# Final RMS norm: the output scaling spread over the scalar, GpSimd and vector engines

A Trainium2 kernel in raw Bass, reviewed for correctness before it was run.

## The reference

~~~python
import jax, jax.numpy as jnp
from jax import lax
import numpy as np
D_MODEL = 1024
BATCH = 1
SEQ = 128
DEPTH = 1
DEC_BATCH = 1
DEC_SEQ = 512
PAST_LEN = 256
GRID_W = 64
D_CONV = 512
CONV_K = 31
D_MLSTM = 512
N_HEADS = 4
HEAD_DIM = D_MLSTM // N_HEADS
CHUNK = 64
N_GROUPS = 4
EXPERTS_PER_GROUP = 4
N_EXPERTS = N_GROUPS * EXPERTS_PER_GROUP
TOP_K_IN_GROUP = 2
D_EXPERT = 256
N_ADA = 6
EPS = 1e-6
N_IN = 2 * D_CONV + 4 * D_MLSTM + 4 * N_HEADS + 2 * D_MODEL
kernel_name = 'hybrid_conv_mlstm_hmoe_diffusion_step'
def _in_splits():
    s0 = D_CONV
    s1 = 2 * D_CONV
    s2 = s1 + D_MLSTM
    s3 = s2 + D_MLSTM
    s4 = s3 + D_MLSTM
    s5 = s4 + D_MLSTM
    s6 = s5 + 4 * N_HEADS
    s7 = s6 + D_MODEL
    return [s0, s1, s2, s3, s4, s5, s6, s7]
def rms_norm(x, g):
    x32 = x.astype(jnp.float32)
    y = x32 * lax.rsqrt(jnp.mean(x32 * x32, axis=-1, keepdims=True) + EPS)
    return (y * g.astype(jnp.float32)).astype(x.dtype)
def layer_norm(x, g, b):
    x32 = x.astype(jnp.float32)
    mu = jnp.mean(x32, axis=-1, keepdims=True)
    xc = x32 - mu
    y = xc * lax.rsqrt(jnp.mean(xc * xc, axis=-1, keepdims=True) + EPS)
    return (y * g.astype(jnp.float32) + b.astype(jnp.float32)).astype(x.dtype)
def depthwise_conv(u, w, b, grid_w):
    B, T, C = u.shape
    if grid_w is not None:
        rows = T // grid_w
        u = u.reshape(B * rows, grid_w, C)
    y = lax.conv_general_dilated(
        u, w[:, None, :].astype(u.dtype), window_strides=(1,),
        padding=[(CONV_K // 2, CONV_K // 2)],
        dimension_numbers=('NWC', 'WIO', 'NWC'), feature_group_count=C)
    return (y + b.astype(y.dtype)).reshape(B, T, C)
def mlstm_dir(q, k, v, i_pre, f_pre, C0, n0, m0):
    B, H, T, Dh = q.shape
    nc = T // CHUNK
    q = q.astype(jnp.float32) * (HEAD_DIM ** -0.5)
    k = k.astype(jnp.float32)
    v = v.astype(jnp.float32)
    li = i_pre.astype(jnp.float32)
    lf = jax.nn.log_sigmoid(f_pre.astype(jnp.float32))
    def chunks(a):
        return jnp.moveaxis(a.reshape(a.shape[:2] + (nc, CHUNK) + a.shape[3:]), 2, 0)
    causal = jnp.tril(jnp.ones((CHUNK, CHUNK), dtype=bool))
    def step(carry, xs):
        C, n, m = carry
        qc, kc, vc, ic, lfc = xs
        bcum = jnp.cumsum(lfc, axis=-1)
        dmat = bcum[..., :, None] - bcum[..., None, :] + ic[..., None, :]
        dmat = jnp.where(causal, dmat, -jnp.inf)
        m_inter = bcum + m[..., None]
        m_t = jnp.maximum(m_inter, jnp.max(dmat, axis=-1))
        w_intra = jnp.exp(dmat - m_t[..., None])
        w_inter = jnp.exp(m_inter - m_t)
        s = jnp.einsum('bhtd,bhsd->bhts', qc, kc) * w_intra
        num = jnp.einsum('bhts,bhsd->bhtd', s, vc) + w_inter[..., None] * jnp.einsum('bhtd,bhde->bhte', qc, C)
        den = jnp.sum(s, axis=-1) + w_inter * jnp.einsum('bhtd,bhd->bht', qc, n)
        h = num / jnp.maximum(jnp.abs(den), jnp.exp(-m_t))[..., None]
        b_last = bcum[..., -1]
        g = b_last[..., None] - bcum + ic
        m_new = jnp.maximum(b_last + m, jnp.max(g, axis=-1))
        wk = jnp.exp(g - m_new[..., None])
        decay = jnp.exp(b_last + m - m_new)
        C_new = decay[..., None, None] * C + jnp.einsum('bhs,bhsd,bhse->bhde', wk, kc, vc)
        n_new = decay[..., None] * n + jnp.einsum('bhs,bhsd->bhd', wk, kc)
        return (C_new, n_new, m_new), h
    init = (C0.astype(jnp.float32), n0.astype(jnp.float32), m0.astype(jnp.float32))
    (C, n, m), h = lax.scan(step, init, (chunks(q), chunks(k), chunks(v), chunks(li), chunks(lf)))
    h = jnp.moveaxis(h, 0, 2).reshape(B, H, T, Dh)
    return h, (C, n, m)
def bi_mlstm(q, k, v, ig, fg, C0, n0, m0):
    hf, (Cf, nf, mf) = mlstm_dir(q, k, v, ig[:, 0], fg[:, 0], C0[:, 0], n0[:, 0], m0[:, 0])
    flip = lambda a: jnp.flip(a, axis=2)
    hb, (Cb, nb, mb) = mlstm_dir(flip(q), flip(k), flip(v), flip(ig[:, 1]), flip(fg[:, 1]),
                                 C0[:, 1], n0[:, 1], m0[:, 1])
    h = hf + flip(hb)
    return h, (jnp.stack([Cf, Cb], axis=1), jnp.stack([nf, nb], axis=1), jnp.stack([mf, mb], axis=1))
def hier_moe(h, p):
    B, T, D = h.shape
    x = h.reshape(B * T, D)
    gl = (x @ p['w_rg']).astype(jnp.float32) + p['b_rg'].astype(jnp.float32)
    gp = jax.nn.softmax(gl, axis=-1)
    gp_sel, gsel = lax.top_k(gp, 1)
    el = (x @ p['w_re']).astype(jnp.float32) + p['b_re'].astype(jnp.float32)
    el = el.reshape(-1, N_GROUPS, EXPERTS_PER_GROUP)
    el_sel = jnp.take_along_axis(el, gsel[:, :, None], axis=1)[:, 0]
    ep = jax.nn.softmax(el_sel, axis=-1)
    topv, topi = lax.top_k(ep, TOP_K_IN_GROUP)
    topv = topv / jnp.sum(topv, axis=-1, keepdims=True)
    weights = gp_sel * topv
    idx = gsel * EXPERTS_PER_GROUP + topi
    combine = jnp.einsum('nk,nke->ne', weights, jax.nn.one_hot(idx, N_EXPERTS, dtype=jnp.float32))
    combine = combine.astype(h.dtype)
    g = jnp.einsum('nd,edf->nef', x, p['w_e_gate'])
    u = jnp.einsum('nd,edf->nef', x, p['w_e_up'])
    act = jax.nn.silu(g) * u * combine[:, :, None]
    out = jnp.einsum('nef,efd->nd', act, p['w_e_down'])
    return out.reshape(B, T, D)
def trunk_layer(x, mod, C0, n0, m0, grid_w, p):
    B, T, _ = x.shape
    shift1, scale1, gate1, shift2, scale2, gate2 = (mod[:, i, None, :] for i in range(N_ADA))
    h = rms_norm(x, p['norm1_g']) * (1 + scale1) + shift1
    z = h @ p['w_in'] + p['b_in']
    a, ga, q, k, v, o, g_if, g_ma, g_mb = jnp.split(z, _in_splits(), axis=-1)
    u = a * jax.nn.sigmoid(ga)
    u = depthwise_conv(u, p['w_dw'], p['b_dw'], grid_w)
    u = jax.nn.silu(layer_norm(u, p['conv_ln_g'], p['conv_ln_b']))
    br_a = u @ p['w_conv_out']
    to_heads = lambda t: t.reshape(B, T, N_HEADS, HEAD_DIM).transpose(0, 2, 1, 3)
    g_if = (g_if.reshape(B, T, 2, 2, N_HEADS) + p['b_gates']).transpose(0, 2, 3, 4, 1)
    hm, st = bi_mlstm(to_heads(q), to_heads(k), to_heads(v), g_if[:, :, 0], g_if[:, :, 1], C0, n0, m0)
    hm = hm * lax.rsqrt(jnp.mean(hm * hm, axis=-1, keepdims=True) + EPS)
    hm = hm.transpose(0, 2, 1, 3).reshape(B, T, D_MLSTM) * p['mlstm_hn_g'].astype(jnp.float32)
    hm = (jax.nn.sigmoid(o.astype(jnp.float32)) * hm).astype(x.dtype)
    br_b = hm @ p['w_mlstm_out']
    mixed = (jax.nn.sigmoid(g_ma) * br_a + jax.nn.sigmoid(g_mb) * br_b) @ p['w_o']
    x = x + gate1 * mixed
    h2 = rms_norm(x, p['norm2_g']) * (1 + scale2) + shift2
    x = x + gate2 * hier_moe(h2, p)
    return x, st
def setup_inputs(seed: int = 0) -> dict:
    key = jax.random.key(seed)
    ks = jax.random.split(key, 32)
    nrm = lambda k, shape, s: jax.random.normal(k, shape, jnp.float32) * s
    D = D_MODEL
    f_bias = jnp.linspace(3.0, 6.0, N_HEADS, dtype=jnp.float32)
    gate_sel = jnp.array([0.0, 1.0], jnp.float32)[None, None, :, None]
    b_gates = nrm(ks[12], (DEPTH, 2, 2, N_HEADS), 0.1) + gate_sel * f_bias
    return {
        'x_prompt': nrm(ks[0], (BATCH, SEQ, D), 1.0),
        'x_sample': nrm(ks[1], (DEC_BATCH, DEC_SEQ, D), 1.0),
        'state_C': nrm(ks[2], (DEC_BATCH, DEPTH, 2, N_HEADS, HEAD_DIM, HEAD_DIM), 0.3),
        'state_n': nrm(ks[3], (DEC_BATCH, DEPTH, 2, N_HEADS, HEAD_DIM), 0.3),
        'state_m': nrm(ks[4], (DEC_BATCH, DEPTH, 2, N_HEADS), 0.5),
        'c': nrm(ks[5], (DEC_BATCH, D), 1.0),
        'c_ctx': nrm(ks[6], (D,), 1.0),
        'norm1_g': 1.0 + nrm(ks[7], (DEPTH, D), 0.05),
        'w_ada': nrm(ks[8], (DEPTH, D, N_ADA * D), 0.5 * D ** -0.5),
        'b_ada': nrm(ks[9], (DEPTH, N_ADA * D), 0.02),
        'w_in': nrm(ks[10], (DEPTH, D, N_IN), D ** -0.5),
        'b_in': nrm(ks[11], (DEPTH, N_IN), 0.02),
        'b_gates': b_gates,
        'w_dw': nrm(ks[13], (DEPTH, CONV_K, D_CONV), CONV_K ** -0.5),
        'b_dw': nrm(ks[14], (DEPTH, D_CONV), 0.02),
        'conv_ln_g': 1.0 + nrm(ks[15], (DEPTH, D_CONV), 0.05),
        'conv_ln_b': nrm(ks[16], (DEPTH, D_CONV), 0.02),
        'w_conv_out': nrm(ks[17], (DEPTH, D_CONV, D), D_CONV ** -0.5),
        'mlstm_hn_g': 1.0 + nrm(ks[18], (DEPTH, D_MLSTM), 0.05),
        'w_mlstm_out': nrm(ks[19], (DEPTH, D_MLSTM, D), D_MLSTM ** -0.5),
        'w_o': nrm(ks[20], (DEPTH, D, D), D ** -0.5),
        'norm2_g': 1.0 + nrm(ks[21], (DEPTH, D), 0.05),
        'w_rg': nrm(ks[22], (DEPTH, D, N_GROUPS), D ** -0.5),
        'b_rg': nrm(ks[23], (DEPTH, N_GROUPS), 0.01),
        'w_re': nrm(ks[24], (DEPTH, D, N_EXPERTS), D ** -0.5),
        'b_re': nrm(ks[25], (DEPTH, N_EXPERTS), 0.01),
        'w_e_gate': nrm(ks[26], (DEPTH, N_EXPERTS, D, D_EXPERT), D ** -0.5),
        'w_e_up': nrm(ks[27], (DEPTH, N_EXPERTS, D, D_EXPERT), D ** -0.5),
        'w_e_down': nrm(ks[28], (DEPTH, N_EXPERTS, D_EXPERT, D), D_EXPERT ** -0.5),
        'norm_final_g': 1.0 + nrm(ks[29], (D,), 0.05),
    }
def reference(x_prompt, x_sample, state_C, state_n, state_m, c, c_ctx, norm1_g, w_ada, b_ada,
              w_in, b_in, b_gates, w_dw, b_dw, conv_ln_g, conv_ln_b, w_conv_out, mlstm_hn_g,
              w_mlstm_out, w_o, norm2_g, w_rg, b_rg, w_re, b_re, w_e_gate, w_e_up, w_e_down,
              norm_final_g):
    B = x_prompt.shape[0]
    zC = jnp.zeros((B, 2, N_HEADS, HEAD_DIM, HEAD_DIM), jnp.float32)
    zn = jnp.zeros((B, 2, N_HEADS, HEAD_DIM), jnp.float32)
    zm = jnp.zeros((B, 2, N_HEADS), jnp.float32)
    xp, xs = x_prompt, x_sample
    new_C, new_n, new_m = [], [], []
    for l in range(DEPTH):
        p = {
            'norm1_g': norm1_g[l], 'w_in': w_in[l], 'b_in': b_in[l], 'b_gates': b_gates[l],
            'w_dw': w_dw[l], 'b_dw': b_dw[l], 'conv_ln_g': conv_ln_g[l], 'conv_ln_b': conv_ln_b[l],
            'w_conv_out': w_conv_out[l], 'mlstm_hn_g': mlstm_hn_g[l], 'w_mlstm_out': w_mlstm_out[l],
            'w_o': w_o[l], 'norm2_g': norm2_g[l], 'w_rg': w_rg[l], 'b_rg': b_rg[l], 'w_re': w_re[l],
            'b_re': b_re[l], 'w_e_gate': w_e_gate[l], 'w_e_up': w_e_up[l], 'w_e_down': w_e_down[l],
        }
        mod_ctx = (jax.nn.silu(c_ctx)[None, :] @ w_ada[l] + b_ada[l]).reshape(1, N_ADA, D_MODEL)
        mod_lat = (jax.nn.silu(c) @ w_ada[l] + b_ada[l]).reshape(-1, N_ADA, D_MODEL)
        xp, (Cl, nl, ml) = trunk_layer(xp, mod_ctx, zC, zn, zm, None, p)
        new_C.append(Cl)
        new_n.append(nl)
        new_m.append(ml)
        xs, _ = trunk_layer(xs, mod_lat, state_C[:, l], state_n[:, l], state_m[:, l], GRID_W, p)
    new_state_C = jnp.stack(new_C, axis=1)
    new_state_n = jnp.stack(new_n, axis=1)
    new_state_m = jnp.stack(new_m, axis=1)
    y_prompt = rms_norm(xp, norm_final_g)
    y_sample = rms_norm(xs, norm_final_g)
    return (y_prompt, y_sample, new_state_C, new_state_n, new_state_m)
_drawn_inputs = setup_inputs
def setup_inputs(seed=0):
    import zlib
    import numpy as np
    out = dict(_drawn_inputs(seed))
    spreads = {}
    factors = {'state_C': 8.0,
     'state_n': 8.0,
     'state_m': 8.0,
     'b_dw': 8.0,
     'conv_ln_g': 6.649,
     'conv_ln_b': 7.014,
     'mlstm_hn_g': 8.0,
     'norm2_g': 2.88,
     'b_rg': 8.0,
     'b_re': 7.197}
    for name, (base, spread) in spreads.items():
        noise = np.random.default_rng([zlib.crc32(name.encode()), seed]).standard_normal(out[name].shape)
        drawn = base * np.exp(spread * noise) if base else spread * noise
        out[name] = __import__('jax').numpy.asarray(drawn.astype(out[name].dtype))
    for name, factor in factors.items():
        out[name] = (out[name] * factor).astype(out[name].dtype)
    return out
~~~

## The kernel before

This version passed the check below.

Parts that the change does not touch are left out, as marked.

~~~python
from contextlib import ExitStack
import concourse.bass as bass
from concourse import mybir
P = 128
D = 1024
KT = D // P
TP, TL = 128, 512
T = TP + TL
NT = T // P
HALF = T // 2
H, HD = 4, 128
DI = H * HD
CT = DI // P
CK = 31
PADW = CK // 2
GW = 64
ROWS = TL // GW
PITCH = GW + PADW
U0 = PADW
U1 = PADW + TP + PADW
UW = U1 + ROWS * PITCH
YW = UW - 2 * PADW
NE, GE, NG = 16, 4, 4
DE = 256
CAP = P
OVER = 9
HEAD = 10
PSUM_TAPS = (CK, CK, CK, CK - HEAD)
NB = NE + OVER
NS = NB + NB % 2
FILL = (NS - NE) // 2
EMPTY = 16
LOOP_AT = 13
POOL_LOOP_AT = 11
SP_LOOP_AT = 15
THREE_UNTIL = POOL_LOOP_AT
FEWER = 2
CH = 2048
RING = 4
NGRP, GRP = 4, 32
NRAW_ADA = 8
EPS = 1e-6
QS = HD ** -0.5
NEG = -1e30
F32, F32R, BF16, I32 = mybir.dt.float32, mybir.dt.float32r, mybir.dt.bfloat16, mybir.dt.int32
ALU = mybir.AluOpType
ACT = mybir.ActivationFunctionType
AX = mybir.AxisListType.X
MUL, ADD, SUB, MAX, MIN = ALU.mult, ALU.add, ALU.subtract, ALU.max, ALU.min
V_CTX, V_C, V_G1, V_BSH, V_BSC, V_BA, V_BGA, V_BQ, V_BK, V_BV, V_BO, V_BMA, V_BMB, V_BDW, V_LG, V_LB, V_HN, NV = (
    0, 8, 16, 24, 32, 40, 44, 48, 52, 56, 60, 64, 72, 80, 84, 88, 92, 96)
C_A, C_GA, C_Q, C_K, C_V, C_O, C_IF = 0, 512, 1024, 1536, 2048, 2560, 3072
C_MA, C_MB = C_IF + 16, C_IF + 16 + D
# ... lines 54 to 77 left out
UNITS = units()
G0 = len(UNITS)
WCOL = {"a": C_A, "ga": C_GA, "q": C_Q, "k": C_K, "v": C_V, "o": C_O, "gma": C_MA, "gmb": C_MB}
ZKINDS = tuple(WCOL)
# ... lines 82 to 94 left out
INPUT_AT = {0: (0,), 1: (1, 2), 2: (3, 4)}
SPLIT_H = {3: 0, 4: 1, 6: 2, 7: 3}
FIRST = (NRAW_ADA, NRAW_ADA + 1)
TILES, TILES_OF = psum_tiles()
TILE_AT = {m: n for n, m in enumerate(TILES)}
UNIT_AT = {m: n for n, m in enumerate(UNITS)}
def halved(g):
    return sum(kind != "ada" for kind, _ in UNITS[:g + 1])
LOW_BY_DVE = tuple(UNIT_AT["gma", i] + 2 for i in range(4))
LOW_PARTS = 4
EARLY_LOW = (NRAW_ADA, NRAW_ADA + 1)
LOAD_ORDER = (0, 1, 2, 3, 4, 8, 5, 6, 7) + tuple(range(9, G0))
# ... lines 107 to 110 left out
LATE_LOW = tuple(g for g in range(UNIT_AT["o", 0] + 1, G0) if UNITS[g][0] != "ada")
def chunk_order(first):
    return [0, 1, 2, 3, 4] if first == 0 else [0, 4, 3, 2, 1]
def build(nc, a, out):
    top = ExitStack()
    block_stack = ExitStack()
    def sem(name):
        return top.enter_context(nc.semaphore(name))
    def keep(name, shape, dt=F32):
        return top.enter_context(nc.sbuf_tensor(name, shape, dt))
    mod_d = nc.dram_tensor("mod_d", [2 * NGRP, 4 * D], F32, kind="Internal").ap()
    h2_d = nc.dram_tensor("h2_d", [T, D], F32, kind="Internal").ap()
    mod2_d = nc.dram_tensor("mod2_d", [2, 4 * D], F32, kind="Internal").ap()
    y_d = nc.dram_tensor("y_d", [NS * CAP, D], F32, kind="Internal").ap()
# ... lines 125 to 138 left out
    m0 = keep("m0", [64, 1])
    rms = keep("rms", [P, 32])
    bqs = keep("bqs", [P, CT])
    lgs = keep("lgs", [P, CT])
    K = 1024
    spans = []
    def place(name, at, shape, dt=F32):
        with ExitStack() as s:
            if at:
                s.enter_context(nc.sbuf_tensor(f"gap_{name}", [P, int(at)], mybir.dt.uint8))
            t = s.enter_context(nc.sbuf_tensor(name, shape, dt))
# ... lines 150 to 257 left out
    bg2 = place("bg2", R0 + 5 * K, [P, 2, D])
    gfb = place("gfb", R0 + 13 * K, [P, D])
    ya = place("ya", 20 * K, [P, NT, D])
    yo = place("yo", 60 * K, [P, NT, D])
    fsq = place("fsq", 84 * K, [P, D])
    hsqr = place("hsqr", 76 * K, [P, D])
    plane = lambda n, w: r1[:, n, 0:NT * w].rearrange("p (t w) -> p t w", w=w)
    rexp = [plane(0, NG), plane(1, 1)]
    psum = top.enter_context(nc.psum_tensor("psum", [P, 8, 512], F32))
# ... lines 267 to 301 left out
    mm_done = sem("mm_done")
    t_done = sem("t_done")
    num_done = sem("num_done")
    cout_st, m_st = sem("cout_st"), sem("m_st")
    hn_inv, hn_rstd, hn_scaled, hn_pe, hmt_done = (
        sem(n) for n in ("hn_inv", "hn_rstd", "hn_scaled", "hn_pe", "hmt_done"))
    o_done = sem("o_done")
    conv_step, ln_pe, ln_cent, ln_sq, ln_inv, ln_rstd, ln_norm, ln_y = (
        sem(n) for n in ("conv_step", "ln_pe", "ln_cent", "ln_sq", "ln_inv", "ln_rstd", "ln_norm", "ln_y"))
    sga_done = sem("sga_done")
    b_hi, b_lo = sem("b_hi"), sem("b_lo")
    ab_done, ab_free = sem("ab_done"), sem("ab_free")
    m_sum, m_hi, m_lo = sem("m_sum"), sem("m_hi"), sem("m_lo")
    mrow_in, mrow_done, mod2_st = sem("mrow_in"), sem("mrow_done"), sem("mod2_st")
    mod_in, gate2_in = sem("mod_in"), sem("gate2_in")
    lgt_pe, lgt_done = sem("lgt_pe"), sem("lgt_done")
    x2_in, x2_done = sem("x2_in"), sem("x2_done")
    wo_done, wo_free = sem("wo_done"), sem("wo_free")
    h2_ss, h2_inv, h2_rstd, h2_dve, h2_pe, h2_ev, lg_done = (
        sem(n) for n in ("h2_ss", "h2_inv", "h2_rstd", "h2_dve", "h2_pe", "h2_ev", "lg_done"))
    h2_st = sem("h2_st")
    rt_x, rt_exp, rt_pe = sem("rt_x"), sem("rt_exp"), sem("rt_pe")
    picked, hots, slots, tables = sem("picked"), sem("hots"), sem("slots"), sem("tables")
    e_hi, e_lo, d_hi, d_lo, e_used = (sem(n) for n in ("e_hi", "e_lo", "d_hi", "d_lo", "e_used"))
    slot_set = sem("slot_set")
    xg_in = [sem(f"xg_in{i}") for i in range(2)]
    xt_done, x_hi, x_lo = sem("xt_done"), sem("x_hi"), sem("x_lo")
    gu_done, sil_done, act_done, at_done, a_hi, a_lo = (
        sem(n) for n in ("gu_done", "sil_done", "act_done", "at_done", "a_hi", "a_lo"))
    y_act, y_dve = sem("y_act"), sem("y_dve")
    y_st = [sem(f"y_st{i}") for i in range(2)]
    yg_in = [sem(f"yg_in{i}") for i in range(NT)]
    f_gated, f_sum, f_ss, f_inv, f_rstd, f_out = (
        sem(n) for n in ("f_gated", "f_sum", "f_ss", "f_inv", "f_rstd", "f_out"))
    f_st = sem("f_st")
    VROWS = [(V_CTX, a["c_ctx"]), (V_C, a["c"][0]), (V_G1, a["norm1_g"][0]),
             (V_BSH, a["b_ada"][0, 0:2 * D]), (V_BA, a["b_in"][0, C_A:C_Q]), (V_BQ, a["b_in"][0, C_Q:C_IF]),
             (V_BMA, a["b_in"][0, C_MA:C_MB + D]), (V_BDW, a["b_dw"][0]), (V_LG, a["conv_ln_g"][0]),
             (V_LB, a["conv_ln_b"][0]), (V_HN, a["mlstm_hn_g"][0])]
    def wsrc(kind, i):
        if kind == "ada":
            return a["w_ada"][0, :, i * 256:(i + 1) * 256].rearrange("(k p) n -> p k n", p=P)
        if kind in WCOL:
            c = WCOL[kind] + i * 256
            return a["w_in"][0, :, c:c + 256].rearrange("(k p) n -> p k n", p=P)
        if kind in ("wc", "wm"):
            w = a["w_conv_out" if kind == "wc" else "w_mlstm_out"]
            return w[0, :, i * 512:(i + 1) * 512].rearrange("(k p) n -> p k n", p=P)
        return a["w_o"][0, :, i * 256:(i + 1) * 256].rearrange("(k p) n -> p k n", p=P)
    def chunk(t, slot, rows):
        return t[:, slot, :].rearrange("p (k n) -> p k n", k=rows)
    def lat(plane, width):
        return conv[:, plane, width:width + ROWS * PITCH].rearrange("p (r w) -> p r w", w=PITCH)[:, :, 0:GW]
    def ab_bank(n):
        return 2 * ((len(TILES) + n) % 2)
    def head_psum(h):
        at = (6, 4)[h % 2] * 512
        return flat[:, at:at + T]
    def accp(c):
        return (4, 5, 0, 1)[c]
    CHAINS = [(h, d) for h in range(H) for d in range(2)]
    hooks = {}
    def raw_landed(eng, g):
        if RING <= g < NRAW_ADA:
            eng.wait_ge(more_in[g % RING], 16)
        else:
            eng.wait_ge(raw_in[g % RING], 16 * loads_of_slot(g))
    VEC_IN = 16 * (len(VROWS) - 1)
    GATE_IN = 16 * 8 + 32
# ... lines 371 to 389 left out
    def h2_out(act, t):
        if t >= 2:
            act.wait_ge(lgt_pe, t - 1)
        for q in range(2):
            act.wait_ge(h2_pe, 2 * t + q + 1)
            act.activation(h2t[:, t % 2, 4 * q:4 * q + 4, :],
                           psum[:, 5 + q, :].rearrange("p (k n) -> p k n", k=4), ACT.Copy).then_inc(h2_ev, 1)
    def logits_out(act, t):
        act.wait_ge(lgt_pe, t + 1)
        act.activation(lgt[:, t, :], psum[:, 4, 0:P], ACT.Copy).then_inc(lgt_done, 1)
    def routing(dve, then):
        rf = r1[:, :, :].rearrange("p a b -> p (a b)")
# ... lines 402 to 428 left out
        W = NT * NE
# ... lines 430 to 540 left out
        def low(s, b):
            pool.wait_ge(d_hi, b + 1)
            n = buffer(b, s)
            pool.tensor_tensor(down_l[n][:, :], down_raw[n][:, :], down_h[:, s, :].bitcast(F32), SUB).then_inc(d_lo, 1)
        for b in range(3):
            known_gather(b)
        for b in range(POOL_LOOP_AT):
            known_gather(b + 3)
            low(b % 2, b)
        pairs = pair_count(pool)
        with pool.Fori(POOL_LOOP_AT // 2, pairs - 2) as p:
            for b, s, _ in pair_slots(p):
                counted_gather(1 - s, b + 3)
                low(s, b)
        counted_gather(0, 2 * pairs)
        low(1, 2 * pairs - 3)
        low(0, 2 * pairs - 2)
        low(1, 2 * pairs - 1)
        pool.wait_ge(y_st[0], 16 * (pairs + 1 + FILL))
        pool.wait_ge(y_st[1], 16 * (pairs + FILL))
        carry(2, row_i[:, 0, 0:1])
        def rows_of(t, i):
            if i:
                pool.wait_ge(yg_in[t], 16)
            pool.indirect_dma_start(out=ya[:, t, :], out_offset=None, in_=y_d,
                                    in_offset=bass.IndirectOffsetOnAxis(ap=row_i[:, t, i:i + 1], axis=0),
                                    bounds_check=NS * CAP - 1, compute_op=ADD if i else ALU.bypass).then_inc(yg_in[t], 16)
        for t in range(NT + 1):
            if t < NT:
                rows_of(t, 0)
            if t:
                rows_of(t - 1, 1)
    block = top.enter_context(nc.Block())
    @block.sync
    def _(sp):
        def gate_inputs():
            sp.wait_ge(consts, 6)
            for d in range(2):
                for f in range(2):
                    rows = slice(32 * d, 32 * d + H)
                    c = C_IF + 8 * d + 4 * f
                    sp.dma_start(gbias[rows, 2 * f:2 * f + 1], a["b_in"][0, c:c + H].rearrange("(h o) -> h o", o=1)).then_inc(gate_in, 16)
                    sp.dma_start(gbias[rows, 2 * f + 1:2 * f + 2], a["b_gates"][0, d, f].rearrange("(h o) -> h o", o=1)).then_inc(gate_in, 16)
                sp.dma_start(m0[rows, :], a["state_m"][0, 0, d].rearrange("(h o) -> h o", o=1)).then_inc(gate_in, 16)
        for t in range(NT):
            src = a["x_prompt"][0] if t == 0 else a["x_sample"][0, (t - 1) * P:t * P, :]
            sp.dma_start(x5[:, t, :], src).then_inc(x_in[t], 16)
        for g in LOAD_ORDER:
            kind, i = UNITS[g]
            src = wsrc(kind, i)
            if RING <= g < NRAW_ADA:
                sp.dma_start(chunk(w_more, g % RING, src.shape[1]), src).then_inc(more_in[g % RING], 16)
                continue
            if g >= NRAW_ADA:
                chunk_used(sp, g - (NRAW_ADA if g < NRAW_ADA + RING else RING))
            sp.dma_start(chunk(w_raw, g % RING, src.shape[1]), src).then_inc(raw_in[g % RING], 16)
            if g == NRAW_ADA + RING - 1:
                gate_inputs()
            n = g - 2 * NRAW_ADA
            if 0 <= n < NS - NE:
                sp.dma_start(y_d[(NE + n) * CAP:(NE + n + 1) * CAP, :],
                             a["x_sample"][0, (n % (NT - 1)) * P:(n % (NT - 1) + 1) * P, :]).then_inc(y_st[n % 2], 16)
            if g >= NRAW_ADA + RING and UNITS[g - RING][0] == "ada":
                ada = UNITS[g - RING][1]
                sp.wait_ge(z_free, TILE_AT["ada", ada] + 1)
                for v in range(2):
                    sp.dma_start(mod_d[NGRP * v:NGRP * (v + 1), (ada - 8) * 256:(ada - 7) * 256],
                                 modrow[v:P:GRP, :]).then_inc(mod_st, 16)
        def gate_up(b, s, pick):
            n = buffer(b, s)
            for c, name in enumerate(("w_e_gate", "w_e_up")):
                if isinstance(b, int) and b < 3:
                    if n == 2:
                        sp.wait_ge(wo_done, 2 * NT)
                    else:
                        chunk_used(sp, G0 - RING + 2 * n + c)
                else:
                    sp.wait_ge(gu_done, b - 2 if isinstance(b, int) and b <= THREE_UNTIL + 1 else b - 1)
                dst, landed = (third_raw[:, c, :], more_in[c]) if n == 2 else (w_raw[:, 2 * n + c, :], raw_in[2 * n + c])
                sp.dma_start(dst.rearrange("p (k n) -> p k n", k=KT), pick(a[name], "(p k) n -> p k n")).then_inc(landed, 16)
        def down_weights(b, s, pick):
            n = buffer(b, s)
            if not isinstance(b, int) or b > THREE_UNTIL + 1:
                sp.wait_ge(e_used, b - 1)
            elif b >= 3:
                sp.wait_ge(e_used, b - 2)
            sp.dma_start(down_raw[n][:, :].rearrange("p (k n) -> p k n", k=2),
                         pick(a["w_e_down"], "(p k) n -> p k n")).then_inc(down_in[n], 16)
        def own(b):
            return lambda w, rows: w[0, b, :, :].rearrange(rows, p=P)
        def by_table(b):
            e = sp.value_load(expert_i[0:1, bass.ds(b, 1)], min_val=0, max_val=NE - 1)
            return lambda w, rows: w[0, bass.ds(e, 1), :, :].rearrange("a " + rows.replace("k n", "(a k) n"), p=P)
        def h2_store(t):
            sp.wait_ge(h2_dve, t + 1)
            sp.dma_start(h2_d[t * P:(t + 1) * P, :], h2[:, t, :]).then_inc(h2_st, 16)
        gate_up(0, 0, own(0))
        for t in range(3):
            h2_store(t)
        gate_up(1, 1, own(1))
        gate_up(2, 0, own(2))
        for t in range(3, NT):
            h2_store(t)
        sp.wait_ge(x2_done, NT)
        down_weights(1, 1, own(1))
        sp.wait_ge(lg_done, 1)
        down_weights(0, 0, own(0))
        sp.wait_ge(h2_st, 16 * NT)
        down_weights(2, 0, own(2))
        gate_up(3, 1, own(3))
        for b in range(4, SP_LOOP_AT):
            gate_up(b, b % 2, own(b))
            down_weights(b - 1, 1 - b % 2, own(b - 1))
        pairs = pair_count(sp)
        with sp.Fori(SP_LOOP_AT // 2, pairs) as p:
            for b, s, _ in pair_slots(p):
                gate_up(b, s, by_table(b))
                down_weights(b - 1, 1 - s, by_table(b - 1))
        down_weights(2 * pairs, 0, by_table(2 * pairs))
        for t in range(NT):
            sp.wait_ge(f_out, t + 1)
            dst = out["y_prompt"][0] if t == 0 else out["y_sample"][0, (t - 1) * P:t * P, :]
            sp.dma_start(dst, yo[:, t, :]).then_inc(f_st, 16)
        sp.wait_ge(f_st, 16 * NT)
    @block.gpsimd
    def _(pool):
        def diagonal(t):
            pool.affine_select(out=t[:, :], in_=t[:, :], compare_op=ALU.not_equal, fill=1.0, base=0,
                               pattern=[[-1, P]], channel_multiplier=1).then_inc(consts, 1)
        pool.memset(ident[:, :], 0.0).then_inc(consts, 1)
        pool.wait_ge(consts, 1)
        diagonal(ident)
        pool.memset(gbias[:, :], 0.0).then_inc(consts, 1)
        pool.memset(m0[:, :], 0.0).then_inc(consts, 1)
        pool.memset(wgh[:, :, :].bitcast(F32), 0.0).then_inc(consts, 1)
        pool.memset(wgl[:, :, :].bitcast(F32), 0.0).then_inc(consts, 1)
        pool.memset(ones[:, :], 1.0).then_inc(consts, 1)
        pool.memset(onesb[:, :], 1.0).then_inc(consts, 1)
        pool.memset(identb[:, :], 0.0).then_inc(consts, 1)
        pool.memset(mask[:, :, :], 0.0).then_inc(consts, 1)
        pool.memset(conv[:, :, :], 0.0).then_inc(consts, 1)
        pool.wait_ge(consts, 11)
        diagonal(identb)
        pool.affine_select(out=mask[:, 0, :], in_=mask[:, 0, :], compare_op=ALU.is_ge, fill=NEG, base=0,
                           pattern=[[1, P]], channel_multiplier=-1).then_inc(consts, 1)
        pool.affine_select(out=mask[:, 1, :], in_=mask[:, 1, :], compare_op=ALU.is_ge, fill=NEG, base=0,
                           pattern=[[-1, P]], channel_multiplier=1).then_inc(consts, 1)
        for g in range(NRAW_ADA, LOW_BY_DVE[0]):
            if g == UNIT_AT["v", 0] - 1:
                pool.wait_ge(h_lo, KT)
                pool.memset(gz[0:64, 5, :], 1.0).then_inc(consts, 1)
                pool.wait_ge(consts, 15)
                pool.memset(gz[0:32, 5, 0:T:P], 0.0).then_inc(consts, 1)
# ... lines 694 to 702 left out
    def _(pe):
# ... lines 704 to 877 left out
        STEP_AT = (2, 3, 5, 6)
# ... lines 879 to 1085 left out
    def _(act):
        def raw_hi(g):
            raw_landed(act, g)
            if g < NRAW_ADA + RING:
                chunk_used(act, g - RING)
            act.activation(w_h[:, g % RING, :], w_raw[:, g % RING, :], ACT.Copy).then_inc(hi_done, 1)
        pair = lambda tile, rows=slice(0, P): psum[rows, bank_of(tile):bank_of(tile) + 2, 0:HALF]
        halves = lambda ap: ap.rearrange("p (q n) -> p q n", q=2)
# ... lines 1094 to 1102 left out
        for t in range(NT):
            act.wait_ge(x_in[t], 16)
            act.activation(junk[:, t, :], x5[:, t, :], ACT.Square, accum_out=rms[:, t:t + 1]).then_inc(x_ss, 1)
        act.wait_ge(cols_done, 1)
        act.wait_ge(x_inv, 1)
        act.activation(rms[:, 8:8 + NT], rms[:, 8:8 + NT], ACT.Sqrt).then_inc(x_rstd, 1)
        def gate_weights():
            act.wait_ge(consts, 6)
            act.wait_ge(gw_in, 16)
            for d in range(2):
                for f in range(2):
                    act.activation(wgh[:, :, 64 * f + 32 * d:64 * f + 32 * d + H],
                                   wgr[:, :, 8 * d + 4 * f:8 * d + 4 * f + H], ACT.Copy).then_inc(wg_hi, 1)
        def input_turned(t):
            for q in range(2):
                n = 2 * t + q
                act.wait_ge(xt_turned, n + 1)
                act.activation(xt[:, 4 * q:4 * q + 4, t * P:(t + 1) * P],
                               psum[:, 2 + n % 2, :].rearrange("p (k n) -> p k n", k=4), ACT.Copy).then_inc(xt_free, 1)
        def load_state(ci):
            h, d = CHAINS[ci]
# ... lines 1124 to 1127 left out
        def turned(kind, h):
# ... lines 1129 to 1131 left out
            dst = vtok[:, h, :, 0:HD] if kind == "v" else ktok[:, h, :, :]
            act.activation(dst, src, ACT.Copy).then_inc(turn_free, 1)
        def gates():
            act.wait_ge(gate_abs, 1)
            act.activation(gz[0:64, 2, :], gz[0:64, 2, :], ACT.Exp, scale=-1.0).then_inc(act_step, 1)
            act.wait_ge(act_step, 1)
            act.activation(gz[0:64, 2, :], gz[0:64, 2, :], ACT.Ln, bias=1.0).then_inc(gate_ln, 1)
        def gates2():
# ... lines 1140 to 1143 left out
            act.activation(gz[64:128, 4, :], gz[0:64, 1, :], ACT.Exp)
            act.activation(gz[0:64, 3, :], gz[0:64, 3, :], ACT.Exp, scale=-1.0).then_inc(gate_rows, 1)
        def state_out(ci):
            h, d = CHAINS[ci]
# ... lines 1148 to 1151 left out
        def high_part(g, part):
            cols = slice(part * (CH // 2), (part + 1) * (CH // 2))
            raw_landed(act, g)
            act.activation(w_h[:, g % RING, cols], w_raw[:, g % RING, cols],
                           ACT.Copy).then_inc(hi_done if part else hi_part, 1)
        def state_share(ci, i):
            h, d = CHAINS[ci]
            n, c, col = NT * ci + i, chunk_order(d)[i], 4 * d + h
            act.wait_ge(mm_done, n + 1)
            act.wait_ge(num_done, n)
            act.activation(inter[:, :], psum[:, 7, 0:HD + 1], ACT.Copy,
                           scale=tokg[:, 1, c, col:col + 1]).then_inc(t_done, 1)
        def chain(ci):
            h, d = CHAINS[ci]
# ... lines 1166 to 1178 left out
            if d == 0:
                act.wait_ge(st_done, h + 1)
                if h:
                    act.wait_ge(p_done, 2 * NT * h)
                act.activation(st[:, :], flat[:, 6 * 512:6 * 512 + T], ACT.Copy).then_inc(st_free, 1)
            for i in range(NT - 1):
                if i:
# ... lines 1186 to 1198 left out
        def evacuate(tile, kind, i):
# ... lines 1200 to 1212 left out
            if (kind, i) == ("gmb", 7):
                act.wait_ge(ln_y, CT)
                act.wait_ge(o_done, H)
                for c in range(CT):
                    act.wait_ge(h_free, c + 1)
                    act.activation(hh[:, c, 0:TP], conv[:, accp(c), 0:TP], ACT.Copy)
                    act.activation(hh[:, c, TP:T].rearrange("p (r w) -> p r w", w=GW), lat(accp(c), U1 - U0), ACT.Copy).then_inc(b_hi, 1)
                for h in range(H):
                    if CT + h < KT - 1:
                        act.wait_ge(h_free, CT + h + 1)
                    else:
                        act.wait_ge(z_done, tile + 1)
                    act.activation(hh[:, CT + h, :], hmt[:, h, :], ACT.Copy).then_inc(b_hi, 1)
            act.wait_ge(z_done, tile + 1)
            bias = lambda base: vcol[:, base + i:base + i + 1]
            def z(dst, func, base, **more):
                act.activation(halves(dst), pair(tile), func, bias=bias(base), **more).then_inc(z_free, 1)
            if kind == "ada":
# ... lines 1231 to 1234 left out
                src = psum[:, tile % 2 if tile < NRAW_ADA else bank_of(tile), 0:256]
                act.activation(modrow[:, :], src, ACT.Copy).then_inc(z_free, 1)
            elif kind == "ga":
                if i >= 2:
# ... lines 1239 to 1242 left out
            elif kind == "gate":
# ... lines 1244 to 1246 left out
                act.activation(halves(gz[0:64, 1, :]), pair(tile, slice(64, P)), ACT.Identity,
                               bias=gsum[:, 1:2]).then_inc(z_free, 1)
                act.activation(vtok[:, :, :, HD], ones[:, 0:H * NT].rearrange("p (h t) -> p h t", h=H), ACT.Copy)
            elif kind == "v":
                if i >= 2:
# ... lines 1252 to 1260 left out
            elif kind == "q":
                act.wait_ge(u_done, CT)
                act.activation(halves(qt[:, i, :]), pair(tile), ACT.Identity, bias=bqs[:, i:i + 1],
                               scale=QS).then_inc(z_free, 1)
                if i == 0:
                    turned("k", H - 1)
# ... lines 1267 to 1269 left out
            elif kind == "o":
# ... lines 1271 to 1273 left out
                for h in ((), (0, 1), (2, 3), ())[i]:
                    act.wait_ge(hn_pe, h + 1)
                    act.activation(hmt[:, h, :], head_psum(h), ACT.Copy,
                                   scale=vcol[:, V_HN + h:V_HN + h + 1]).then_inc(hmt_done, 1)
                if i == 3:
                    act.activation(sga[:, :, :], sga[:, :, :], ACT.Sigmoid).then_inc(sga_done, 1)
            elif kind == "gmb":
# ... lines 1281 to 1288 left out
                if i == 3:
                    act.wait_ge(ln_inv, 1)
                    act.activation(lnr[:, :], lnr[:, :], ACT.Sqrt).then_inc(ln_rstd, 1)
                    for c in range(CT):
                        act.wait_ge(ln_norm, c + 1)
                        act.activation(conv[:, accp(c), 0:YW], conv[:, accp(c), 0:YW], ACT.Silu,
                                       bias=vcol[:, V_LB + c:V_LB + c + 1], scale=vcol[:, V_LG + c:V_LG + c + 1]).then_inc(ln_y, 1)
        for g, (kind, i) in enumerate(UNITS):
            if NRAW_ADA + 2 <= g + 2 < G0 and kind != "wm" and UNITS[g + 2][0] != "ada" and g + 2 not in LOW_BY_DVE:
# ... lines 1298 to 1302 left out
            if g < NRAW_ADA:
                act.wait_ge(tiny_done, g + 1)
                act.activation(mods[:, g, :], psum[:, g % 2, 256:260], ACT.Copy).then_inc(mods_in, 1)
            if g == NRAW_ADA - 3:
                raw_hi(EARLY_LOW[0])
            if g in SPLIT_H:
                for k in range(2 * SPLIT_H[g], 2 * SPLIT_H[g] + 2):
                    act.wait_ge(h_mod, k + 1)
                    act.activation(hh[:, k, :], xt[:, k, :], ACT.Copy).then_inc(h_hi, 1)
            if g == NRAW_ADA - 1:
                raw_hi(EARLY_LOW[1])
# ... lines 1314 to 1328 left out
            if kind == "wc":
                for m in range(4 * i, 4 * i + 4):
                    act.wait_ge(m_sum, m + 1)
                    act.activation(mh[:, m, :], mrg[:, m % 2, 0, :], ACT.Copy).then_inc(m_hi, 1)
                if i == 1:
                    act.wait_ge(ab_done, 16)
# ... lines 1335 to 1337 left out
        def w_hi(s, b, u, c):
            n = buffer(b, s)
            landed = 16 * loads(b, s, u)
            if c == 2:
                act.wait_ge(down_in[n], landed + 16 * (n == 2))
                act.activation(down_h[:, s, :], down_raw[n][:, :], ACT.Copy).then_inc(d_hi, 1)
            else:
                if n == 2:
                    act.wait_ge(more_in[c], landed + 16)
                else:
                    act.wait_ge(raw_in[2 * n + c], landed + 16 * loads_of_slot(G0 + 2 * n + c) - 16)
                act.activation(w_h[:, 2 * s + c, :], raw_of(b, s, c), ACT.Copy).then_inc(e_hi, 1)
        for t in range(NT):
            act.wait_ge(x2_done, t + 1)
            act.activation(hsqr[:, :], x2[:, t, :], ACT.Square, accum_out=rms[:, 16 + t:17 + t]).then_inc(h2_ss, 1)
            act.wait_ge(h2_inv, t + 1)
            act.activation(rms[:, 24 + t:25 + t], rms[:, 24 + t:25 + t], ACT.Sqrt).then_inc(h2_rstd, 1)
            if t >= 2:
                h2_out(act, t - 2)
# ... lines 1357 to 1363 left out
        load_mod(act, 3, bg2, gate2_in)
        act.dma_start(gfb[:, :], a["norm_final_g"].rearrange("(o n) -> o n", o=1).to_broadcast([P, D])).then_inc(gate2_in, 16)
        for c in range(2):
            w_hi(0, 0, 0, c)
# ... lines 1368 to 1371 left out
        def x_high(s, b, q, first=False):
# ... lines 1373 to 1375 left out
            act.activation(xh[:, s, 4 * q:4 * q + 4, :], psum[:, 2 + q, :].rearrange("p (k n) -> p k n", k=4),
                           ACT.Copy).then_inc(x_hi, 1)
        def a_high(b, first=False):
            act.wait_ge(at_done, b + 1)
            if not first:
                act.wait_ge(e_used, b)
            act.activation(ah[:, :, :], psum[:, 4, 0:DE].rearrange("p (j n) -> p j n", j=2), ACT.Copy).then_inc(a_hi, 1)
        def y_left(s, j, b, first=False):
            act.wait_ge(e_used, b + 1)
            if not first:
                act.wait_ge(y_st[s], 16 * (j + FILL))
            act.activation(yy[:, s, 0:512], psum[:, 5, :], ACT.Copy).then_inc(y_act, 1)
        def store_y(s, b):
            act.wait_ge(y_act, b + 1)
# ... lines 1390 to 1398 left out
            if not last:
                for q in range(2):
                    x_high(1 - s, b + 1, q, early == 0)
            if early >= 2:
                store_y(s, b - 2)
            if not last:
                for c in range(2):
                    w_hi(1 - s, b + 1, u + s, c)
            act.wait_ge(gu_done, b + 1)
            if early > 0:
                act.wait_ge(act_done, b)
            act.activation(sil[:, :], psum[:, s, 0:DE], ACT.Silu).then_inc(sil_done, 1)
            w_hi(s, b, u, 2)
            if early > 0:
                y_left(1 - s, u - 1 + s, b - 1, early == 1)
        for b in range(LOOP_AT):
            slot(b, b % 2, b // 2)
        pairs = pair_count(act)
        with act.Fori(LOOP_AT // 2, pairs - 1) as p:
            for one in pair_slots(p):
                slot(*one)
        slot(*pair_slots(pairs - 1)[0])
        slot(*pair_slots(pairs - 1)[1], last=True)
        a_high(2 * pairs)
        store_y(1, 2 * pairs - 1)
        y_left(0, pairs, 2 * pairs)
        store_y(0, 2 * pairs)
        for t in range(NT):
            act.wait_ge(f_sum, t + 1)
            act.activation(fsq[:, :], yo[:, t, :], ACT.Square, accum_out=rms[:, t:t + 1]).then_inc(f_ss, 1)
            act.wait_ge(f_inv, t + 1)
            act.activation(rms[:, 8 + t:9 + t], rms[:, 8 + t:9 + t], ACT.Sqrt).then_inc(f_rstd, 1)
        act.wait_ge(cout_st, 32 * len(CHAINS))
        act.wait_ge(m_st, 32)
    @block.vector
    def _(dve):
        steps = [0]
        def then(ins):
            steps[0] += 1
            ins.then_inc(dve_step, 1)
            dve.wait_ge(dve_step, steps[0])
        dve.memset(cs[:, :, :], 0.0).then_inc(zeroed, 1)
        dve.wait_ge(consts, 2)
        dve.tensor_reduce(pick[:, :], ident[:, :].rearrange("p (j v) -> p v j", j=NGRP), AX, ADD).then_inc(pick_done, 1)
        dve.wait_ge(pe_start, 2)
        dve.tensor_copy(vcol[:, :], psum[:, 6, 128:128 + NV])
        dve.tensor_copy(taps[:, :], psum[:, 6, 256:256 + CK * CT]).then_inc(cols_done, 1)
        dve.wait_ge(cols_done, 1)
        dve.tensor_scalar(bqs[:, :], vcol[:, V_BQ:V_BQ + CT], QS, None, MUL)
        dve.wait_ge(x_ss, NT)
        then(dve.tensor_scalar(rms[:, 8:8 + NT], rms[:, 0:NT], 1.0 / D, EPS, MUL, ADD))
        dve.reciprocal(rms[:, 8:8 + NT], rms[:, 8:8 + NT]).then_inc(x_inv, 1)
        dve.wait_ge(x_rstd, 1)
        for t in range(NT):
            dve.tensor_scalar(x5[:, t, :], x5[:, t, :], rms[:, 8 + t:9 + t], None, MUL).then_inc(x_scaled, 1)
        def early_low(n):
            g = EARLY_LOW[n]
            dve.wait_ge(hi_done, halved(g))
            dve.tensor_tensor(w_l[:, g % RING, :], w_raw[:, g % RING, :], w_h[:, g % RING, :].bitcast(F32),
                              SUB).then_inc(lo_early, 1)
        dve.wait_ge(xt_free, 2 * NT)
        for i in range(KT // 2):
            if i == 3:
                early_low(0)
            ks = slice(2 * i, 2 * i + 2)
# ... lines 1464 to 1569 left out
        NSTEP = NT * len(CHAINS)
        TAPS_IN = [0]
# ... lines 1572 to 1689 left out
        LOW_AFTER_MERGE = {0: ("wc", 1), 1: ("wm", 1), 5: ("wo", 0), 6: ("wo", 1)}
# ... lines 1691 to 1731 left out
        for t in range(NT):
            add_mixed(NT + t)
            v = min(t, 1)
            dve.wait_ge(h2_ss, t + 1)
            then(dve.tensor_scalar(rms[:, 24 + t:25 + t], rms[:, 16 + t:17 + t], 1.0 / D, EPS, MUL, ADD))
            dve.reciprocal(rms[:, 24 + t:25 + t], rms[:, 24 + t:25 + t]).then_inc(h2_inv, 1)
            dve.wait_ge(h2_rstd, t + 1)
            then(dve.scalar_tensor_tensor(out=h2[:, t, :], in0=x2[:, t, :], scalar=rms[:, 24 + t:25 + t],
                                          in1=bsc[:, v, :], op0=MUL, op1=MUL))
            dve.tensor_tensor(h2[:, t, :], h2[:, t, :], bsh[:, v, :], ADD).then_inc(h2_dve, 1)
# ... lines 1742 to 1771 left out
            if early > 0:
                a_low(b - 1)
            if not last:
                for q in range(2):
                    x_low(1 - s, b + 1, q)
                w_lo(1 - s, b + 1, 0)
            dve.wait_ge(sil_done, b + 1)
            if early > 0:
                dve.wait_ge(at_done, b)
            weight = wslot[:, b:b + 1] if isinstance(b, int) else wslot[:, bass.ds(b, 1)]
            dve.scalar_tensor_tensor(out=act_[:, :], in0=psum[:, s, DE:2 * DE], scalar=weight, in1=sil[:, :],
                                     op0=MUL, op1=MUL).then_inc(act_done, 1)
            if not last:
                w_lo(1 - s, b + 1, 1)
            if early > 0:
                y_right(1 - s, u - 1 + s, b - 1, early == 1)
        for b in range(LOOP_AT):
            slot(b, b % 2, b // 2)
        pairs = pair_count(dve)
        with dve.Fori(LOOP_AT // 2, pairs - 1) as p:
            for one in pair_slots(p):
                slot(*one)
        slot(*pair_slots(pairs - 1)[0])
        slot(*pair_slots(pairs - 1)[1], last=True)
        a_low(2 * pairs)
        dve.wait_ge(d_hi, 2 * pairs + 1)
        dve.tensor_tensor(down_l[0][:, :], down_raw[0][:, :], down_h[:, 0, :].bitcast(F32), SUB).then_inc(d_lo, 1)
        y_right(0, pairs, 2 * pairs)
        dve.wait_ge(gate2_in, 48)
        def last_norm(t):
            dve.wait_ge(f_rstd, t + 1)
            dve.scalar_tensor_tensor(out=yo[:, t, :], in0=yo[:, t, :], scalar=rms[:, 8 + t:9 + t], in1=gfb[:, :],
                                     op0=MUL, op1=MUL).then_inc(f_out, 1)
        for t in range(NT + 1):
            if t < NT:
                dve.wait_ge(yg_in[t], 32)
                dve.tensor_tensor(yo[:, t, :], ya[:, t, :], bg2[:, min(t, 1), :], MUL).then_inc(f_gated, 1)
            if t:
                dve.wait_ge(f_ss, t)
                then(dve.tensor_scalar(rms[:, 7 + t:8 + t], rms[:, t - 1:t], 1.0 / D, EPS, MUL, ADD))
                dve.reciprocal(rms[:, 7 + t:8 + t], rms[:, 7 + t:8 + t]).then_inc(f_inv, 1)
            if t < NT:
                dve.wait_ge(f_gated, t + 1)
                dve.tensor_tensor(yo[:, t, :], yo[:, t, :], x2[:, t, :], ADD).then_inc(f_sum, 1)
            if t:
                last_norm(t - 1)
    top.close()
_INS = ["x_prompt", "x_sample", "state_C", "state_n", "state_m", "c", "c_ctx", "norm1_g", "w_ada", "b_ada", "w_in", "b_in",
        "b_gates", "w_dw", "b_dw", "conv_ln_g", "conv_ln_b", "w_conv_out", "mlstm_hn_g", "w_mlstm_out", "w_o", "norm2_g",
        "w_rg", "b_rg", "w_re", "b_re", "w_e_gate", "w_e_up", "w_e_down", "norm_final_g"]
_OUTS = [("y_prompt", (1, TP, D)), ("y_sample", (1, TL, D)), ("new_C", (1, 1, 2, H, HD, HD)), ("new_n", (1, 1, 2, H, HD)),
         ("new_m", (1, 1, 2, H))]
def kernel(**inputs):
    import numpy as np
    import concourse.bacc as bacc
    from concourse.bass_utils import run_bass_kernel_spmd
    nc = bacc.Bacc("TRN2", target_bir_lowering=False, num_devices=1)
    arrays, a, out = {}, {}, {}
    for name in _INS:
        x = np.ascontiguousarray(inputs[name])
        arrays[f"in_{name}"] = x
        a[name] = nc.dram_tensor(f"in_{name}", x.shape, mybir.dt.from_np(x.dtype), kind="ExternalInput").ap()
    for name, shape in _OUTS:
        out[name] = nc.dram_tensor(f"out_{name}", shape, F32, kind="ExternalOutput").ap()
    build(nc, a, out)
    r = run_bass_kernel_spmd(nc, [arrays], core_ids=[0])
    return tuple(r.results[0][f"out_{name}"] for name, _ in _OUTS)
~~~

## The change

The closing normalisation of the five token tiles was finished entirely on VectorE by one `scalar_tensor_tensor` per tile, which made that engine wait for each square root before it could go on. The change gives tiles 0 to 3 to two other engines: ScalarE multiplies `yo` by the reciprocal RMS in place, and GpSimd then multiplies by the broadcast `gfb`. VectorE keeps only the last tile, where no further work is left to overlap. Two semaphores, `f_scaled` and `f_last`, carry the new hand-offs, and the store loop picks the semaphore that belongs to each tile.

~~~diff
--- before.py
+++ after.py
@@ -330,10 +330,10 @@
         sem(n) for n in ("gu_done", "sil_done", "act_done", "at_done", "a_hi", "a_lo"))
     y_act, y_dve = sem("y_act"), sem("y_dve")
     y_st = [sem(f"y_st{i}") for i in range(2)]
     yg_in = [sem(f"yg_in{i}") for i in range(NT)]
-    f_gated, f_sum, f_ss, f_inv, f_rstd, f_out = (
-        sem(n) for n in ("f_gated", "f_sum", "f_ss", "f_inv", "f_rstd", "f_out"))
+    f_scaled, f_last, f_gated, f_sum, f_ss, f_inv, f_rstd, f_out = (
+        sem(n) for n in ("f_scaled", "f_last", "f_gated", "f_sum", "f_ss", "f_inv", "f_rstd", "f_out"))
     f_st = sem("f_st")
     VROWS = [(V_CTX, a["c_ctx"]), (V_C, a["c"][0]), (V_G1, a["norm1_g"][0]),
              (V_BSH, a["b_ada"][0, 0:2 * D]), (V_BA, a["b_in"][0, C_A:C_Q]), (V_BQ, a["b_in"][0, C_Q:C_IF]),
              (V_BMA, a["b_in"][0, C_MA:C_MB + D]), (V_BDW, a["b_dw"][0]), (V_LG, a["conv_ln_g"][0]),
@@ -569,8 +569,11 @@
             if t < NT:
                 rows_of(t, 0)
             if t:
                 rows_of(t - 1, 1)
+        for t in range(NT - 1):
+            pool.wait_ge(f_scaled, t + 1)
+            pool.tensor_tensor(yo[:, t, :], yo[:, t, :], gfb[:, :], MUL).then_inc(f_out, 1)
     block = top.enter_context(nc.Block())
     @block.sync
     def _(sp):
         def gate_inputs():
@@ -657,9 +660,9 @@
                 gate_up(b, s, by_table(b))
                 down_weights(b - 1, 1 - s, by_table(b - 1))
         down_weights(2 * pairs, 0, by_table(2 * pairs))
         for t in range(NT):
-            sp.wait_ge(f_out, t + 1)
+            sp.wait_ge(f_out if t < NT - 1 else f_last, t + 1 if t < NT - 1 else 1)
             dst = out["y_prompt"][0] if t == 0 else out["y_sample"][0, (t - 1) * P:t * P, :]
             sp.dma_start(dst, yo[:, t, :]).then_inc(f_st, 16)
         sp.wait_ge(f_st, 16 * NT)
     @block.gpsimd
@@ -1427,8 +1430,11 @@
             act.wait_ge(f_sum, t + 1)
             act.activation(fsq[:, :], yo[:, t, :], ACT.Square, accum_out=rms[:, t:t + 1]).then_inc(f_ss, 1)
             act.wait_ge(f_inv, t + 1)
             act.activation(rms[:, 8 + t:9 + t], rms[:, 8 + t:9 + t], ACT.Sqrt).then_inc(f_rstd, 1)
+            if t < NT - 1:
+                act.wait_ge(f_rstd, t + 1)
+                act.activation(yo[:, t, :], yo[:, t, :], ACT.Copy, scale=rms[:, 8 + t:9 + t]).then_inc(f_scaled, 1)
         act.wait_ge(cout_st, 32 * len(CHAINS))
         act.wait_ge(m_st, 32)
     @block.vector
     def _(dve):
@@ -1800,9 +1806,9 @@
         dve.wait_ge(gate2_in, 48)
         def last_norm(t):
             dve.wait_ge(f_rstd, t + 1)
             dve.scalar_tensor_tensor(out=yo[:, t, :], in0=yo[:, t, :], scalar=rms[:, 8 + t:9 + t], in1=gfb[:, :],
-                                     op0=MUL, op1=MUL).then_inc(f_out, 1)
+                                     op0=MUL, op1=MUL).then_inc(f_last, 1)
         for t in range(NT + 1):
             if t < NT:
                 dve.wait_ge(yg_in[t], 32)
                 dve.tensor_tensor(yo[:, t, :], ya[:, t, :], bg2[:, min(t, 1), :], MUL).then_inc(f_gated, 1)
@@ -1812,9 +1818,9 @@
                 dve.reciprocal(rms[:, 7 + t:8 + t], rms[:, 7 + t:8 + t]).then_inc(f_inv, 1)
             if t < NT:
                 dve.wait_ge(f_gated, t + 1)
                 dve.tensor_tensor(yo[:, t, :], yo[:, t, :], x2[:, t, :], ADD).then_inc(f_sum, 1)
-            if t:
+            if t == NT:
                 last_norm(t - 1)
     top.close()
 _INS = ["x_prompt", "x_sample", "state_C", "state_n", "state_m", "c", "c_ctx", "norm1_g", "w_ada", "b_ada", "w_in", "b_in",
         "b_gates", "w_dw", "b_dw", "conv_ln_g", "conv_ln_b", "w_conv_out", "mlstm_hn_g", "w_mlstm_out", "w_o", "norm2_g",
~~~

## The check

The check is the build for the chip, then a run in the instruction-level simulator with its race detector on. The run must end, and the outputs must be finite and agree with the reference within bounds. The ways it can end:

A. it passes
B. a data race: two accesses to the same memory (SBUF, PSUM or DRAM) that nothing orders, a PSUM bank conflict among them
C. a semaphore race: a wait that different increments can meet, or an increment or clear that is not ordered with a wait and can change what the wait sees
D. deadlock or hang: instructions wait on each other for ever, whether the build finds the cycle, the simulator stops, or the run times out
E. NaN or inf turns up in an output or on the way
F. wrong values: finite, but they differ from the reference by more than the check allows
G. a read of memory that was never written or still holds another tile's data, or an access out of bounds
H. the build refuses the kernel: no space, an operand or instruction that the hardware rules do not allow, or a check of the builder such as low-precision accumulation
I. the chip stops the program with an error

## The review, before the run

**`yo[:, t, :]`, tiles 0 to 3.** This is the riskiest buffer, because three engines now write it.
- VectorE writes the gated product, waits `f_gated`, adds `x2` and increments `f_sum`.
- ScalarE waits `f_sum >= t+1` and squares it. It rewrites the tile only after `act.wait_ge(f_inv, t + 1)`. VectorE produces that `f_inv` after waiting `f_ss`, so the Square has completed before the in-place Copy.
- GpSimd waits `f_scaled >= t+1` and multiplies in place. SP waits `f_out >= t+1` before the store.
- VectorE does not touch tile t again after `f_sum` when t < 4. The chain is closed.

**`gfb` read by GpSimd.** This place deserves the least trust, because GpSimd has no wait on `gate2_in`. The order is transitive. `dve.wait_ge(gate2_in, 48)` comes before VectorE's final loop, and that loop raises `f_sum`. ScalarE waits on `f_sum` and raises `f_scaled`, on which GpSimd waits. The wait of 48 is the full count of the three loads (two from `load_mod`, one for `gfb`), so the data has landed. GpSimd and VectorE may read `gfb` together, but nobody writes it then.

**`rms` columns.** The Sqrt writes column 8+t and raises `f_rstd`. The new Copy waits `act.wait_ge(f_rstd, t + 1)` before using it as scale, so the same-engine read-after-write is guarded. VectorE writes column 7+t in trip t, so each tile has its own column among 8 to 12. The accumulators use columns 0 to 4. Removing VectorE's per-tile `f_rstd` wait exposes no reuse.

**Last tile.** `if t == NT` calls `last_norm(4)`, which waits `f_rstd >= 5`. ScalarE raises that at t = 4 and skips the Copy there, so VectorE alone scales this tile. VectorE's own add is ordered through `f_sum`, ScalarE's Square and `f_ss`.

**Counts.**
- `f_scaled`: 4 increments by ScalarE; GpSimd waits 1 to 4.
- `f_out`: 4 increments by GpSimd alone; SP waits 1 to 4.
- `f_last`: 1 increment by VectorE; SP waits 1.
- `f_ss`, `f_inv`, `f_rstd`, `f_sum`: 5 each, as before.
- `f_st`: five stores, 80, which matches `16 * NT`.

Splitting `f_out` from `f_last` matters. Each keeps a single incrementing engine, so no wait can be met by the wrong producer.

**Deadlock.** ScalarE at tile t waits `f_inv` t+1, which VectorE raises in trip t+1, for t < 4 after `yg_in[t+1] >= 32`. Every gather, including the accumulating ones, is issued by GpSimd before its first `f_scaled` wait, and none depends on the final norm. VectorE waits on nothing from GpSimd's multiplies. In trip 5 VectorE waits `f_ss >= 5`, which needs ScalarE past tile 3's Copy, and that needs only `f_rstd >= 4`. There is no cycle. SP stores in tile order and only consumes.

**Gathers against `yo`.** The indirect DMAs write `ya` at 20K to 40K. `yo` is at 60K to 80K and `fsq` at 84K to 88K. `hsqr` shares bytes with `yo[:, 4, :]`, but its use is earlier and its placement is unchanged.

**Legality.** ScalarE Copy with a `[P, 1]` scale is already used for `inter` and `hmt`. GpSimd `tensor_tensor` is already used in `low`. All three operands are float32 SBUF tiles of shape `[128, 1024]` with no PSUM involved. No SBUF is added. Two semaphores are added; the visible code declares under 90 of the 256 the Trainium skill's overview gives, though some declarations are not shown.

**Numerics.** The order is still (yo × rstd) × gfb in fp32. The skill's ScalarE activation page lists copy among the functions found in every table set, so following Sqrt with Copy selects no wrong table.

**Uninitialised reads.** Every operand of the new instructions is written on the chains above.

Chances: A 94%, B 2%, C 1%, D 1%, E 0.3%, F 0.5%, G 0.2%, H 0.8%, I 0.2%.
Forecast: A.

## The result

The version passed the check. It also gave the right result on a Trainium2 chip.

## An earlier try

An earlier version of this change failed with a semaphore race:

~~~text
SemaphoreRace: DVE (I-8666) increments semaphore 253:f_out from 4 to 5 and is not ordered after SP (I-449)'s wait for it >= 1, which can be met by Pool (I-735) (incremented it to 1) and also by this update: on hardware the wait may pass after either.
~~~

From that version to this one:

~~~diff
--- before.py
+++ after.py
@@ -325,20 +325,20 @@
     e_hi, e_lo, d_hi, d_lo, e_used = (sem(n) for n in ("e_hi", "e_lo", "d_hi", "d_lo", "e_used"))
     slot_set = sem("slot_set")
     xg_in = [sem(f"xg_in{i}") for i in range(2)]
     xt_done, x_hi, x_lo = sem("xt_done"), sem("x_hi"), sem("x_lo")
     gu_done, sil_done, act_done, at_done, a_hi, a_lo = (
         sem(n) for n in ("gu_done", "sil_done", "act_done", "at_done", "a_hi", "a_lo"))
     y_act, y_dve = sem("y_act"), sem("y_dve")
     y_st = [sem(f"y_st{i}") for i in range(2)]
     yg_in = [sem(f"yg_in{i}") for i in range(NT)]
-    f_scaled, f_gated, f_sum, f_ss, f_inv, f_rstd, f_out = (
-        sem(n) for n in ("f_scaled", "f_gated", "f_sum", "f_ss", "f_inv", "f_rstd", "f_out"))
+    f_scaled, f_last, f_gated, f_sum, f_ss, f_inv, f_rstd, f_out = (
+        sem(n) for n in ("f_scaled", "f_last", "f_gated", "f_sum", "f_ss", "f_inv", "f_rstd", "f_out"))
     f_st = sem("f_st")
     VROWS = [(V_CTX, a["c_ctx"]), (V_C, a["c"][0]), (V_G1, a["norm1_g"][0]),
              (V_BSH, a["b_ada"][0, 0:2 * D]), (V_BA, a["b_in"][0, C_A:C_Q]), (V_BQ, a["b_in"][0, C_Q:C_IF]),
              (V_BMA, a["b_in"][0, C_MA:C_MB + D]), (V_BDW, a["b_dw"][0]), (V_LG, a["conv_ln_g"][0]),
              (V_LB, a["conv_ln_b"][0]), (V_HN, a["mlstm_hn_g"][0])]
     def wsrc(kind, i):
         if kind == "ada":
             return a["w_ada"][0, :, i * 256:(i + 1) * 256].rearrange("(k p) n -> p k n", p=P)
         if kind in WCOL:
@@ -655,19 +655,19 @@
             gate_up(b, b % 2, own(b))
             down_weights(b - 1, 1 - b % 2, own(b - 1))
         pairs = pair_count(sp)
         with sp.Fori(SP_LOOP_AT // 2, pairs) as p:
             for b, s, _ in pair_slots(p):
                 gate_up(b, s, by_table(b))
                 down_weights(b - 1, 1 - s, by_table(b - 1))
         down_weights(2 * pairs, 0, by_table(2 * pairs))
         for t in range(NT):
-            sp.wait_ge(f_out, t + 1)
+            sp.wait_ge(f_out if t < NT - 1 else f_last, t + 1 if t < NT - 1 else 1)
             dst = out["y_prompt"][0] if t == 0 else out["y_sample"][0, (t - 1) * P:t * P, :]
             sp.dma_start(dst, yo[:, t, :]).then_inc(f_st, 16)
         sp.wait_ge(f_st, 16 * NT)
     @block.gpsimd
     def _(pool):
         def diagonal(t):
             pool.affine_select(out=t[:, :], in_=t[:, :], compare_op=ALU.not_equal, fill=1.0, base=0,
                                pattern=[[-1, P]], channel_multiplier=1).then_inc(consts, 1)
         pool.memset(ident[:, :], 0.0).then_inc(consts, 1)
@@ -1801,19 +1801,19 @@
         slot(*pair_slots(pairs - 1)[1], last=True)
         a_low(2 * pairs)
         dve.wait_ge(d_hi, 2 * pairs + 1)
         dve.tensor_tensor(down_l[0][:, :], down_raw[0][:, :], down_h[:, 0, :].bitcast(F32), SUB).then_inc(d_lo, 1)
         y_right(0, pairs, 2 * pairs)
         dve.wait_ge(gate2_in, 48)
         def last_norm(t):
             dve.wait_ge(f_rstd, t + 1)
             dve.scalar_tensor_tensor(out=yo[:, t, :], in0=yo[:, t, :], scalar=rms[:, 8 + t:9 + t], in1=gfb[:, :],
-                                     op0=MUL, op1=MUL).then_inc(f_out, 1)
+                                     op0=MUL, op1=MUL).then_inc(f_last, 1)
         for t in range(NT + 1):
             if t < NT:
                 dve.wait_ge(yg_in[t], 32)
                 dve.tensor_tensor(yo[:, t, :], ya[:, t, :], bg2[:, min(t, 1), :], MUL).then_inc(f_gated, 1)
             if t:
                 dve.wait_ge(f_ss, t)
                 then(dve.tensor_scalar(rms[:, 7 + t:8 + t], rms[:, t - 1:t], 1.0 / D, EPS, MUL, ADD))
                 dve.reciprocal(rms[:, 7 + t:8 + t], rms[:, 7 + t:8 + t]).then_inc(f_inv, 1)
             if t < NT:
~~~

## Which parts matter

Each of these was run through the same check:

- the change without its part at lines 573 to 573 (from `block = top.enter_context(nc.Block())`) of the kernel before: deadlocked ("DeadlockException: Deadlock detected! / simulate(): machine quiescent with 5 timeline(s) still parked — deadlock: /   core 0 I-449: parked on SemWait { wait: SyncWait { sync_type: semaphore, id: 254, ant_name: Some("f_out"), wait_mode: sem_ge_imm, wait_value: Some(1), wait_reg: None }, receive_overhead_ns: 0 }")
- the change without its part at lines 661 to 661 (from `sp.wait_ge(f_out, t + 1)`) of the kernel before: deadlocked ("DeadlockException: Deadlock detected! / simulate(): machine quiescent with 5 timeline(s) still parked — deadlock: /   core 0 I-457: parked on SemWait { wait: SyncWait { sync_type: semaphore, id: 254, ant_name: Some("f_out"), wait_mode: sem_ge_imm, wait_value: Some(5), wait_reg: None }, receive_overhead_ns: 0 }")

## Why

The version holds because each tile of `yo` moves along a single chain of semaphores, and each semaphore that SP's stores wait on has one incrementing engine.

**Who raises the store's semaphore.** This is the place an earlier try decides. There GpSimd raised `f_out` for tiles 0 to 3 and VectorE raised it for tile 4. The tool refused it: VectorE's increment "is not ordered after SP (I-449)'s wait for it >= 1, which can be met by Pool (I-735) (incremented it to 1) and also by this update". VectorE's `last_norm(4)` waits only for `f_rstd >= 5`, and nothing makes it wait for GpSimd's first multiply. By reading, an early VectorE increment could have let SP store tile 0 before it was multiplied by `gfb`. Now `last_norm` raises `f_last`, and SP waits `f_out if t < NT - 1 else f_last`.

**The counts.** With `NT` at 5, GpSimd's `for t in range(NT - 1)` gives four increments of `f_out`, and VectorE gives one of `f_last`. Two runs with a part left out test the count of `f_out`; neither tests that of `f_last`.
- Without the GpSimd loop, SP's first store wait asks for `f_out` at 1. No engine raises `f_out` any more, since `last_norm` raises `f_last`. The run ended with I-449 parked on value 1.
- With SP's old wait kept, the four earlier store waits stand before the fifth in SP's code and pass. The fifth asks for 5, and GpSimd's loop ends at 4. The run ended with I-457 parked on value 5.

In both runs the missing increment does not exist anywhere, so no cycle is needed to explain the stop. The messages count five parked timelines but print one, so the other four are not identified.

**The scale operand.** ScalarE writes `rms[:, 8 + t:9 + t]` with Sqrt and then reads it as `scale`. The line `act.wait_ge(f_rstd, t + 1)` between them orders the two. Dropping it is a small slip on one engine; the Trainium skill's VectorE page reports stale reads on a chip for similar pairs, among them a ScalarE accumulator output used as the next `scale`. Not run.

**In-place rewrite of `yo`.** ScalarE's Copy follows `f_inv >= t+1`. VectorE raises that only after `f_ss`, which ScalarE's Square raises. VectorE's own last write of the tile was signalled by `f_sum`. After that VectorE touches other tiles.

**`gfb` on GpSimd.** GpSimd has no wait of its own on `gate2_in`. The order runs from `dve.wait_ge(gate2_in, 48)` through `f_sum` and ScalarE's `f_scaled`. The race detector accepted this; no run removes a link of it.

**Where the GpSimd loop stands.** In GpSimd's code all gathers come before the first `f_scaled` wait. Suppose the multiply of tile t stood before `rows_of(t + 1, 1)`. GpSimd would wait for `f_scaled`, hence for the `f_inv` of VectorE's trip t+1. In that trip the reciprocal stands after `dve.wait_ge(yg_in[t], 32)`, whose count needs the later gather. That would be a cycle. Not run.

The evidence does not settle whether the change is faster, nor how close each ordering comes to failing.

## On a chip

The result states that this version also gave the right values on a Trainium2 chip, so the pass was borne out there. The run is only reported as a right result, so whether other timings would also be right rests on the code, where every hand-off of `yo`, `rms` and `gfb` in the printed closing loops is ordered by waits.

## The review in hindsight

The forecast was right. The step that decided it is "Splitting `f_out` from `f_last` matters. Each keeps a single incrementing engine, so no wait can be met by the wrong producer." That is what the earlier try got wrong, and the review derived it from the count table alone. Its count for `f_out`, four by GpSimd alone, also matches where the two runs with a part left out stopped.

One sentence of the legality paragraph was true as written but gave weak support: "the visible code declares under 90 of the 256 the Trainium skill's overview gives, though some declarations are not shown." The tool messages put `f_out` at id 253 in the earlier try and at id 254 once `f_last` was added. `f_st` is declared right after it, so if ids are handed out in order of declaration it has 255, the last of 256. Room for the new semaphore was therefore probably much tighter than the visible count suggested. The review flagged that declarations were missing; the ids came only with the tool text.

## What to carry to other kernels

When work of one stage is split over engines that nothing orders among themselves, and a wait asks for less than the total, give each producing engine its own completion semaphore, or check that its increments are ordered against every wait that the other engine's increments can meet. Then recount: change the consumer's waits with the producers' loop ranges, since a leftover wait for 5 against 4 increments hangs. Keep a wait between an instruction that writes a per-partition scalar and the next one on the same engine that reads it.
